# A change to a kernel

A Trainium2 kernel in raw Bass. Each change is traced through the code before it is run; then its result is given, and at the end why.

## The inputs

From the reference program:

~~~python
D_MODEL = 1024
BATCH = 1
SEQ = 512
DEPTH = 1
N_MEM = 256
A_HEADS = 8
HEAD_DIM = 64
A_WIDTH = A_HEADS * HEAD_DIM
IDX_HEADS = 4
IDX_DIM = 64
TOPK_MAX = 256
Q_BLOCK = 128
B_GROUPS = 8
B_WIDTH = D_MODEL - A_WIDTH
CONV_B_WIDTH = 31
MIX_WIDTH = A_WIDTH + B_WIDTH
ROPE_THETA = 500000.0
ROT_DIM = HEAD_DIM // 4
CROSS_HEADS = 4
CROSS_HEAD_DIM = D_MODEL // CROSS_HEADS
D_FF = 2816
FFN_CONV_WIDTH = 3
EPS = 1e-6
IN_SPLITS = (A_WIDTH, HEAD_DIM, HEAD_DIM, IDX_HEADS * IDX_DIM, IDX_DIM, IDX_HEADS, 2 * B_WIDTH)
IN_COLS = sum(IN_SPLITS)
CHUNK = 64
MIX_WIDTH_2 = D_MODEL
LRU_WIDTH = MIX_WIDTH_2 // 2
ATT_WIDTH = MIX_WIDTH_2 - LRU_WIDTH
LRU_BLOCKS = 8
LRU_BLOCK_W = LRU_WIDTH // LRU_BLOCKS
CONV_W = 4
LRU_C = 8.0
ATT_HEADS = 8
ATT_HEAD_DIM = ATT_WIDTH // ATT_HEADS
D_FF_2 = -(-8 * D_MODEL // (3 * 256)) * 256
IN_COLS_2 = 2 * LRU_WIDTH + 3 * ATT_WIDTH
_drawn_inputs = setup_inputs
def setup_inputs(seed=0):
    out = dict(first_inputs(seed))
    for name, value in second_inputs(seed + 1).items():
        if name != "x":
            out[name + "_2"] = value
    return out
def setup_inputs(seed=0):
    import zlib
    import numpy as np
    out = dict(_drawn_inputs(seed))
    spreads = {}
    factors = {'norm_mix_g': 2.844,
     'ln_b_g': 3.506,
     'ln_b_b': 3.075,
     'norm_cross_g': 8.0,
     'norm_mem_g': 8.0,
     'norm_ffn_g': 3.397,
     'ffn_conv_b': 4.715,
     'b_rg_2': 50.956,
     'b_ig_2': 27.656}
    for name, (base, spread) in spreads.items():
        noise = np.random.default_rng([zlib.crc32(name.encode()), seed]).standard_normal(out[name].shape)
        drawn = base * np.exp(spread * noise) if base else spread * noise
        out[name] = __import__('jax').numpy.asarray(drawn.astype(out[name].dtype))
    for name, factor in factors.items():
        out[name] = (out[name] * factor).astype(out[name].dtype)
    return out
~~~

## The kernel

This version passes the check below. Parts that the changes do not touch are left out, as marked.

~~~python
import numpy as np
import concourse.bass as bass
from concourse import mybir
# ... lines 4 to 9 stand in the diff
P = 128
T = 512
QB = T // P
D = 1024
KB = D // P
F = 2816
FB = F // P
FH = FB // 2
HALF = 64
A_HEADS = 8
IDX_HEADS = 4
# ... lines 21 to 32 left out
GEMMS = (("in", 16), ("kc", 8), ("vc", 8), ("out", 8), ("qc", 8), ("oc", 8), ("ffn", 2 * FB),
         ("down", 16), ("in2", 20), ("out2", 8), ("ffn2", 2 * FB), ("down2", 16))
CHUNK, TILE = {}, {}
_c = _t = 0
for _name, _n in GEMMS:
    CHUNK[_name], TILE[_name] = _c, _t
# ... lines 39 to 54 left out
        self.eng, self.sem, self.at = eng, sem, 0
# ... lines 56 to 60 left out
    def then(self, ins):
        self.step(ins)
        self.settle()
# ... lines 64 to 69 left out
def build(nc, w8, w11, xT, memT, mem, positions, params, blockdiag, out):
    ctx = ExitStack()
    with ctx:
        def sb(name, shape, dt=F32, where=ctx):
            return where.enter_context(nc.sbuf_tensor(name, shape, dt))
        def sem(name):
            return ctx.enter_context(nc.semaphore(name))
        sb("to_2048", [P, 224])
        weights_raw = sb("weights_raw", [P, 2, FH * P + P])
        weights_high = sb("weights_high", [P, 2, FH * P + P], F32R)
        weights_low = sb("weights_low", [P, 2, FH * P + P], F32R)
        residual = sb("residual", [P, KB, T])
        a_high = sb("a_high", [P, KB, T], F32R)
        a_low = sb("a_low", [P, KB, T], F32R)
        par = sb("par", [P, 336])
        small = sb("small", [P, 96])
        ident = sb("ident", [P, P])
        ones = sb("ones", [P, P])
        rotate = sb("rotate", [P, P])
# ... lines 89 to 95 stand in the diff
        def col(name, n=0, width=1):
            c = PCOL[name]
            return par[:, c + n:c + n + width]
        def dcol(name, n):
            return par[:, bass.ds(PCOL[name] + n, 1)]
        eps = small[:, 0:1]
        tok_sum = small[:, 1:7]
        tok_root = small[:, 7:13]
        tok_factor = small[:, 13:19]
# ... lines 105 to 119 left out
        vc = sb("vc", [P, MB, D], where=s12)
# ... lines 121 to 166 left out
        h_high = sb("h_high", [P, FB, T], F32R, s3)
        h_low = sb("h_low", [P, FB, T], F32R, s3)
        gated = sb("gated", [P, 528], where=s3)
        work = sb("work", [P, 2, T], where=s3)
        y_tok = sb("y_tok", [P, QB, D], where=s3)
# ... lines 172 to 191 left out
        acc = ctx.enter_context(nc.psum_tensor("acc", [P, 2, T], F32))
        aux = [ctx.enter_context(nc.psum_tensor(f"aux{i}", [P, T], F32)) for i in range(6)]
        chunk_landed = [sem("chunk_landed0"), sem("chunk_landed1")]
        weight_high = sem("weight_high")
        weight_low = sem("weight_low")
# ... lines 197 to 201 left out
        summed = sem("summed")
        sums_ready = sem("sums_ready")
        root_ready = sem("root_ready")
# ... lines 205 to 208 left out
        consts_ready = sem("consts_ready")
# ... lines 210 to 296 left out
        breaks = sem("breaks")
        taken = sem("taken")
        takenT = sem("takenT")
        takenT_ready = sem("takenT_ready")
        stick_heads = sem("stick_heads")
        att_out = sem("att_out")
# ... lines 303 to 311 stand in the diff
        SQ = {"out": 0, "wo": 8, "down": 16, "ylru": 32, "yatt": 36, "out2": 40, "down2": 48}
# ... lines 313 to 318 stand in the diff
        CONV = [(n, k) for n in (2, 3) for k in range(TAPS)] + [(1, k) for k in range(SHARED_TAPS, TAPS)]
        INDEX = [(qb, 2 * half + i) for half in range(2) for qb in range(1, QB) for i in range(2)]
        def adds_before(i):
            return sum(k > 0 for _, k in PRODUCTS[:i])
        FIRST_PLAN = [("tile", 0, 0, KB), ("tile", 1, 0, KB), ("tile", 2, 0, 4), ("sum",), ("key_turn", 0),
                      ("spread",), ("wi",), ("query_turn", 0), ("key", 0), ("query", 0), ("tile", 2, 4, KB),
# ... lines 325 to 328 left out
        FIRST_PLAN += [("causal",), ("glu_scale", 0)]
# ... lines 330 to 451 left out
        def _(sp):
            def load(m, s, src, cols):
                sp.wait_ge(weight_low, 2 * m + s - 1)
                sp.dma_start(weights_raw[:, s, 0:cols], src).then_inc(chunk_landed[s], 16)
            sp.dma_start(weights_raw[:, 0, 0:KB * P], w8[0]).then_inc(chunk_landed[0], 16)
            for k in range(KB):
                if k == 2:
                    sp.dma_start(weights_raw[:, 1, 0:KB * P], w8[1]).then_inc(chunk_landed[1], 16)
                sp.dma_start(residual[:, k], xT[:, k]).then_inc(x_in[k], 16)
# ... lines 461 to 467 left out
            with sp.Fori(0, 8) as m:
                for s in range(2):
                    load(m + CHUNK["down"] // 2, s,
                         w11[bass.ds(2 * m + s, 1)].rearrange("a p n -> (a p) n"), FH * P)
            with sp.Fori(CHUNK["in2"] // 2, CHUNK["down2"] // 2) as m:
                for s in range(2):
                    load(m, s, w8_chunk(2 * m + s - 16), KB * P)
            with sp.Fori(0, 8) as m:
                for s in range(2):
                    load(m + CHUNK["down2"] // 2, s,
                         w11[bass.ds(2 * m + s + 16, 1)].rearrange("a p n -> (a p) n"), FH * P)
            for tt in range(QB):
                sp.wait_ge(out_ready, tt + 1)
                sp.dma_start(out[tt * P:(tt + 1) * P, :], y_tok[:, tt]).then_inc(stored, 16)
            sp.wait_ge(stored, 16 * QB)
        @block.gpsimd
        def _(pool):
            made = [0]
            def then(ins):
                made[0] += 1
                ins.then_inc(consts_ready, 1)
                pool.wait_ge(consts_ready, made[0])
            g = nc.gpsimd
            then(g.memset(ident[:], 0.0))
            then(g.affine_select(out=ident[:], in_=ident[:], compare_op=ALU.not_equal, fill=1.0, base=0,
                                 pattern=[[-1, P]], channel_multiplier=1))
# ... lines 494 to 500 stand in the diff
                                 fill=-1.0, base=-8, pattern=[[-HALF, 2], [-1, 8]], channel_multiplier=1))
            then(g.affine_select(out=heads[:, :, 8:16], in_=heads[:, :, 8:16], compare_op=ALU.not_equal,
                                 fill=1.0, base=0, pattern=[[-HALF, 2], [-1, 8]], channel_multiplier=1))
            copies = twice[:].rearrange("p (a b) -> p a b", b=HALF)
            then(g.affine_select(out=copies, in_=copies, compare_op=ALU.not_equal, fill=1.0, base=0,
                                 pattern=[[0, 2], [-1, HALF]], channel_multiplier=1))
            both = rotate_twice[:].rearrange("p (a b) -> p a b", b=HALF)
            then(g.affine_select(out=both[:, :, 0:8], in_=both[:, :, 0:8], compare_op=ALU.not_equal,
                                 fill=-1.0, base=-8, pattern=[[0, 2], [-1, 8]], channel_multiplier=1))
            then(g.affine_select(out=both[:, :, 8:16], in_=both[:, :, 8:16], compare_op=ALU.not_equal,
                                 fill=1.0, base=0, pattern=[[0, 2], [-1, 8]], channel_multiplier=1))
# ... lines 512 to 517 stand in the diff
                g.tensor_tensor(weights_low[:, s, 0:cols], weights_raw[:, s, 0:cols],
                                weights_high[:, s, 0:cols].bitcast(F32), ALU.subtract
                                ).then_inc(weight_low, 1)
            def lows(first, end, cols):
                with pool.Fori(first // 2, end // 2) as m:
                    for s in range(2):
                        low(m, s, cols)
# ... lines 525 to 528 left out
            for what, *n in FIRST_PLAN:
# ... lines 530 to 532 left out
                elif what == "fill" and n[2] == KB:
# ... lines 534 to 536 left out
                elif what == "mem_scale":
                    for k in range(*n):
                        pool.wait_ge(memT_in, 16)
                        pool.wait_ge(params_in, 16)
                        g.tensor_scalar(mem_raw[:, k], mem_raw[:, k], col("g_mem", k), None, ALU.mult
# ... lines 542 to 547 left out
                elif what == "glu_scale":
                    b, s = j // 2, j % 2
                    pool.wait_ge(row_ready, 1)
                    pool.wait_ge(tile_out[s], TILE["in"] // 2 + 2 + b + 1)
# ... lines 552 to 557 left out
                elif what == "product" and PRODUCTS[j][1] > 0:
# ... lines 559 to 562 left out
                    g.tensor_tensor(conv[:, b], conv[:, b], product[:, j % 2], ALU.add
                                    ).then_inc(last_conv_steps, 1)
            for first, end, cols in ((CHUNK["out"] + 6, CHUNK["down"], KB * P),
                                     (CHUNK["down"], CHUNK["in2"], FH * P),
                                     (CHUNK["in2"], CHUNK["in2"] + 2, KB * P)):
                lows(first, end, cols)
            pool.wait_ge(chunk_done, CHUNK["in2"])
            for b in range(QB):
                g.memset(v2[:, b], 0.0).then_inc(v2_clear, 1)
                low(CHUNK["in2"] // 2 + 1 + b // 2, b % 2, KB * P)
# ... lines 573 to 579 stand in the diff
            own = Steps(act, act_steps)
            act.dma_start(par[:, 0:PCOLS], params).then_inc(params_in, 16)
            act.dma_start(sine[:].bitcast(I32), positions.partition_broadcast(P)).then_inc(positions_in, 16)
            def high(m, s, cols=KB * P):
                act.wait_ge(chunk_landed[s], 16 * (m + 1))
                act.wait_ge(chunk_done, 2 * m + s - 1)
                a.copy(weights_high[:, s, 0:cols], weights_raw[:, s, 0:cols]).then_inc(weight_high, 1)
            def high_next(m, s, cols=KB * P):
                high(m + 1, s, cols)
            def tile_done(m, s):
                act.wait_ge(chunk_done, 2 * m + s + 1)
            def first_high(s):
                act.wait_ge(chunk_landed[s], 16)
                a.copy(weights_high[:, s, 0:KB * P], weights_raw[:, s, 0:KB * P]).then_inc(weight_high, 1)
            def square_x(k):
                if k >= 4:
                    act.wait_ge(x_summed, max(k - 4, 1))
                a.activation(gate[:, k % 4], residual[:, k], ACT.Square).then_inc(x_squared, 1)
            act.wait_ge(consts_ready, 4)
            own.step(a.activation(tok_root[:, 5:6], eps, ACT.Sqrt))
            first_high(0)
            act.wait_ge(params_in, 16)
            for k in range(KB):
                act.wait_ge(x_in[k], 16)
                a.activation(a_high[:, k], residual[:, k], ACT.Copy, scale=col("g_mix", k)
# ... lines 605 to 611 left out
            def tile_ends(n):
# ... lines 613 to 620 left out
                if n < 4:
                    a.copy(dst, acc[:, n % 2]).then_inc(tile_out[n % 2], 1)
                    high_next(n // 2, n % 2)
                else:
                    high_next(n // 2, n % 2)
                    a.copy(dst, acc[:, n % 2]).then_inc(tile_out[n % 2], 1)
            def fill_ends(n):
                q = CHUNK["kc"] + n
                high_next(q // 2, q % 2)
                if n >= KB and n % 4 == 3:
                    act.wait_ge(chunk_done, q + 1)
                    act.wait_ge(mem_factor, 1)
                    for b in range(MB):
                        at_ = (n - KB) // 4 * T
                        a.activation(vc[:, b, at_:at_ + T], acc[:, b], ACT.Copy,
                                     scale=tok_factor[:, QB + b:QB + b + 1]).then_inc(tile_out[b], 1)
# ... lines 637 to 648 left out
            for what, *n in FIRST_PLAN:
# ... lines 650 to 666 left out
                elif what == "mem_high":
                    for k in range(*n):
                        act.wait_ge(mem_scaled, k + 1)
                        a.copy(m_high[:, k], mem_raw[:, k]).then_inc(mem_high, 1)
# ... lines 671 to 678 left out
                elif what == "index":
                    act.wait_ge(index_logits, j + 1)
                    w = (INDEX[j][0] + 1) * P
                    a.activation(aux[j % 4][:, 0:w], aux[j % 4][:, 0:w], ACT.Relu,
                                 scale=HALF ** -0.5 * IDX_HEADS ** -0.5).then_inc(rel_ready, 1)
# ... lines 684 to 688 left out
                elif what == "chosen":
                    act.wait_ge(angle_ready, 3)
                    a.activation(sp[:, 0:4], sp[:, 0:4], ACT.Exp, scale=-1.0).then_inc(softplus_exp, 1)
                elif what == "logits":
# ... lines 693 to 699 left out
                    a.activation(prob[:, j % 3, 0:w], masked[:, j % 2, 0:w], ACT.Exp, scale=-1.0,
                                 bias=least[:, j % 2:j % 2 + 1],
                                 accum_out=head_total[qb % 2][:, h:h + 1]).then_inc(prob_raw, 1)
                elif what == "prob":
# ... lines 704 to 707 left out
                    a.copy(probT[:, j % 2, 0:w], turn_bank(what, j)[:, 0:w]).then_inc(probT_ready, 1)
# ... lines 709 to 715 left out
                elif what == "heads":
# ... lines 717 to 719 left out
                    a.copy(att_inverse[:], turn_bank(what, j)[:]).then_inc(inverse_out, 1)
# ... lines 721 to 724 left out
                elif what == "mean":
                    for b in range(4):
                        act.wait_ge(centred, b + 1)
                        a.activation(gate[:, b], conv[:, b], ACT.Square).then_inc(centred_squared, 1)
# ... lines 729 to 732 left out
                elif what == "ln_spread":
                    for b in range(4):
                        act.wait_ge(ln_scaled, b + 1)
                        own.then(a.activation(conv[:, b], conv[:, b], ACT.Silu, scale=col("ln_g", b),
                                              bias=col("ln_b", b)))
                        a.copy(a_high[:, 4 + b], conv[:, b]).then_inc(b_high_ready, 1)
            def take_root(rt, bank, width):
                act.wait_ge(sums_ready, rt + 1)
                a.activation(tok_root[:, 0:QB], bank[:, 0:QB], ACT.Sqrt, scale=1.0 / width, bias=eps
                             ).then_inc(root_ready, 1)
            def residual_tile(m, s, n, sq, op, gain, dst):
                act.wait_ge(tile_out[s], m + 1)
                if sq is not None:
                    act.wait_ge(summed, sq + n)
                    a.activation(square[:], residual[:, bass.ds(n, 1)], ACT.Square
                                 ).then_inc(squared, 1)
                a.activation(dst[:, bass.ds(n, 1)], residual[:, bass.ds(n, 1)], ACT.Copy,
                             scale=dcol(gain, n)).then_inc(operand_high, 1)
# ... lines 751 to 755 left out
            def cross_step(step):
                if step < len(CROSS):
# ... lines 758 to 760 left out
                    a.activation(xprob[:, step % 3], xmasked[:, step % 2], ACT.Exp, scale=-1.0,
                                 bias=least[:, step % 2:step % 2 + 1],
# ... lines 763 to 773 left out
                if j >= 0 and j % QB == QB - 1:
                    h = CROSS[j][0]
                    for d in range(2):
                        act.wait_ge(x_heads_done, 2 * h + d + 1)
                        a.copy(o_high[:, 2 * h + d], aux[4 + d][:]).then_inc(operand_high, 1)
# ... lines 779 to 792 left out
            def ffn(name, dst, last_cols, rt, base_):
                def pair(m, n, first=False, cols=KB * P):
# ... lines 795 to 799 left out
                    else:
                        act.wait_ge(tile_out[0], TILE[name] // 2 + n + 1)
                    a.activation(work[:, 0], work[:, 0], ACT.Silu).then_inc(silu_ready, 1)
                    high_next(m, 1, cols)
                    act.wait_ge(hidden_ready, base_ + n + 1)
                    a.copy(dst[:, bass.ds(n, 1)], work[:, bass.ds(1, 1)]).then_inc(operand_high, 1)
                base = CHUNK[name] // 2
# ... lines 807 to 811 left out
            def down_tile(m, t, s, n, next_cols):
# ... lines 813 to 815 left out
                act.wait_ge(summed, SQ["down"] + 2 * n)
                a.activation(square[:], residual[:, bass.ds(n, 1)], ACT.Square).then_inc(squared, 1)
                a.activation(work[:, bass.ds(0, 1)], residual[:, bass.ds(n, 1)], ACT.Square,
                             scale=dcol("g_final", n)).then_inc(squared, 1)
                a.activation(a_high[:, bass.ds(n, 1)], residual[:, bass.ds(n, 1)], ACT.Copy,
                             scale=both_gains[:, bass.ds(n, 1)]).then_inc(operand_high, 1)
# ... lines 822 to 832 left out
            a.activation(tok_root[:, 0:QB], scaled_sum, ACT.Sqrt, scale=1.0 / D, bias=eps
                         ).then_inc(root_ready, 1)
# ... lines 835 to 838 left out
            def squares(src, n, before_, count, sem_):
                act.wait_ge(sem_, count)
                act.wait_ge(summed, before_)
                a.activation(square[:], src[:, n], ACT.Square).then_inc(squared, 1)
            def high_parts(src, block0):
                for n in range(4):
                    act.wait_ge(y_scaled, block0 + n + 1)
                    a.copy(y_high[:, block0 + n], src[:, n]).then_inc(operand_high, 1)
            def stick_step(step):
                if step % 8 == 3 and step > 3:
                    p = step // 8 - 1
                    act.wait_ge(stick_heads, 8 * (p + 1))
                    a.copy(q2[:, p], aux[4][:]).then_inc(att_out, 1)
                if step < len(STICK):
                    p, qb, sub = STICK[step]
# ... lines 854 to 857 left out
                    a.activation(take[:, step % 3, 0:w], aux[sub][:, 0:w], ACT.Sigmoid,
                                 scale=HALF ** -0.5).then_inc(breaks, 1)
                    if step >= 2:
                        act.wait_ge(taken, step - 1)
                    a.activation(stay[:, step % 2, 0:w], aux[sub][:, 0:w], ACT.Sigmoid,
                                 scale=-HALF ** -0.5).then_inc(breaks, 1)
                j = step - 2
                if 0 <= j < len(STICK):
# ... lines 866 to 869 left out
                    a.copy(takeT[:, j % 2, 0:w], aux[2 + j % 2][:, 0:w]).then_inc(takenT_ready, 1)
            for what, *n in REC_PLAN:
# ... lines 872 to 879 left out
                elif what == "gate":
# ... lines 881 to 884 left out
                    a.activation(gates[:, r], aux[2 + (2 * j + r) % 4][:], ACT.Sigmoid,
                                 bias=col(("b_rg", "b_ig")[r], j)).then_inc(lgates_ready, 1)
# ... lines 887 to 890 left out
                elif what == "turn":
# ... lines 892 to 894 left out
                    for sub in range(2):
                        a.copy(v2[:, :, 2 * j + sub, sub * HALF:(sub + 1) * HALF],
                               blocks[:, :, sub * HALF:(sub + 1) * HALF]).then_inc(v2_out, 1)
                elif what == "root":
                    act.wait_ge(tanh_ready, j + 1)
                    act.wait_ge(tanh_used, j + 1)
                    a.activation(body, body, ACT.Sqrt).then_inc(lroot_ready, 1)
                elif what == "square":
# ... lines 903 to 907 left out
                elif what == "lru_sum":
                    take_root(RT["ylru"], aux[5], 4 * P)
# ... lines 910 to 913 left out
                elif what == "att_sum":
                    take_root(RT["yatt"], aux[5], 4 * P)
                elif what == "att_scale":
                    high_parts(q2, 4)
            for n in range(KB):
                if n % 2:
                    q = CHUNK["out2"] + 4 + n // 2
                    high_next(q // 2, q % 2)
                residual_tile(TILE["out2"] // 2 + 4 + n // 2, n % 2, n, SQ["out2"], OP["out2"], "g_ffn2", a_high)
            ffn("ffn2", h_high, FH * P, RT["out2"], FB)
            def back(n):
# ... lines 925 to 937 stand in the diff
                if n >= 2:
                    act.wait_ge(outT_done, n - 1)
# ... lines 940 to 951 stand in the diff
            own = Steps(dve, dve_steps)
            own.step(v.memset(glu[:, :, 0:TAPS - 1], 0.0))
            own.step(v.memset(kiT[0:HALF, 1], 0.0))
            own.step(v.memset(kT[0:HALF, 1], 0.0))
            own.step(v.memset(v_pad[:, 0, :, HALF:P], 0.0))
# ... lines 957 to 959 left out
            def add_x(j):
# ... lines 961 to 963 left out
                other = square_sum[:] if j > 1 else gate[:, 0]
                v.tensor_tensor(square_sum[:], other, gate[:, j % 4], ALU.add).then_inc(x_summed, 1)
            dve.wait_ge(params_in, 16)
            for k in range(KB):
                dve.wait_ge(x_in[k], 16)
                dve.wait_ge(operand_high, OP["x"] + k + 1)
                v.scalar_tensor_tensor(a_low[:, k], residual[:, k], col("g_mix", k),
# ... lines 971 to 978 left out
            own.then(v.tensor_scalar(sine[:], cosine[:], col("freq"), None, ALU.mult))
# ... lines 980 to 992 left out
            def rope(t, plain, table, bank):
# ... lines 994 to 997 left out
                v.tensor_tensor(t, t, bank, ALU.add).then_inc(roped, 1)
# ... lines 999 to 1034 left out
            for what, *n in FIRST_PLAN:
                j = n[0] if n else 0
                if what == "sum":
                    dve.wait_ge(token_root, 1)
                    v.reciprocal(tok_factor[:, 0:QB], tok_root[:, 0:QB]).then_inc(x_factor, 1)
# ... lines 1040 to 1053 left out
                elif what == "v":
                    dve.wait_ge(v_done, 1)
                    blocks = aux[5][:].rearrange("p (b f) -> p b f", f=P)
                    for sub in range(2):
                        v.tensor_tensor(v_pad[:, sub, :, sub * HALF:(sub + 1) * HALF], blocks[:, :, HALF:P],
                                        by_token(tok_factor, HALF), ALU.mult).then_inc(v_out, 1)
# ... lines 1060 to 1095 left out
                elif what == "mem_root":
                    dve.wait_ge(mem_root, 1)
                    v.reciprocal(tok_factor[:, QB:QB + MB], tok_root[:, QB:QB + MB]).then_inc(mem_factor, 1)
# ... lines 1099 to 1106 left out
                elif what == "logits":
# ... lines 1108 to 1115 left out
                    v.tensor_tensor_reduce(out=masked[:, j % 2, 0:w], in0=aux[h % 2][:, 0:w], in1=mask,
                                           scale=-HALF ** -0.5, scalar=3e38, op0=ALU.add, op1=ALU.min,
# ... lines 1118 to 1121 left out
                elif what == "total":
# ... lines 1123 to 1125 left out
                    v.reciprocal(head_inverse, head_total[j % 2]).then_inc(inverse_ready, 1)
# ... lines 1127 to 1138 left out
                elif what == "mean":
                    dve.wait_ge(mean_ready, 1)
                    for b in range(4):
                        v.scalar_tensor_tensor(conv[:, b], aux[5][:], -1.0 / (4 * P), conv[:, b], ALU.mult,
                                               ALU.add).then_inc(centred, 1)
                elif what == "variance":
                    dve.wait_ge(ln_root, 1)
                    v.reciprocal(tok_factor[:, 0:QB], tok_root[:, 0:QB]).then_inc(ln_factor, 1)
# ... lines 1147 to 1162 left out
            def token_factor(rt):
                dve.wait_ge(root_ready, rt + 1)
                v.reciprocal(tok_factor[:, 0:QB], tok_root[:, 0:QB]).then_inc(factor_ready, 1)
# ... lines 1166 to 1174 left out
            def add_squares(count, total_, squares, to=None):
                dve.wait_ge(squared, count)
                v.tensor_tensor(total_ if to is None else to, total_, squares, ALU.add).then_inc(summed, 1)
# ... lines 1178 to 1181 left out
            def second_half(name, to, gain, dst_high, dst_low):
                own.then(v.memset(aux[5][:], 0.0))
                for n in range(KB):
# ... lines 1185 to 1191 left out
                    dve.wait_ge(summed, SQ[to] + n + 1)
# ... lines 1193 to 1231 left out
            def ffn(name, dst_high, dst_low, op, base, taps):
                def pair(i):
# ... lines 1234 to 1238 left out
                    if taps:
# ... lines 1240 to 1245 left out
                        v.scalar_tensor_tensor(work[:, 0], gated[:, 0:T], dcol("fconv_w", c), work[:, 0],
                                               ALU.mult, ALU.add).then_inc(gate_ready, 1)
                    dve.wait_ge(chunk_done, CHUNK[name] + 2 * i + 2)
                    v.tensor_tensor(work[:, 1], acc[:, 1], row_factor[:], ALU.mult).then_inc(tile_out[1], 1)
                    dve.wait_ge(tile_out[1], t + 1)
                    dve.wait_ge(silu_ready, base + i + 1)
                    v.tensor_tensor(work[:, 1], work[:, 1], work[:, 0], ALU.mult).then_inc(hidden_ready, 1)
                    dve.wait_ge(hidden_ready, base + i + 1)
# ... lines 1254 to 1276 left out
            def down(i):
                for s in range(2):
# ... lines 1279 to 1283 left out
                    dve.wait_ge(summed, SQ["down"] + 2 * n + 2)
            own.run(0, KB // 2, 0, down)
            dve.wait_ge(root_ready, RT["down"] + 1)
            v.reciprocal(first_factor, tok_root[:, 0:QB]).then_inc(factor_ready, 1)
            dve.wait_ge(factor_ready, RT["down"] + 1)
            dve.wait_ge(sums_ready, RT["down"] + 2)
            own.then(v.tensor_tensor(scaled_sum, aux[1][:, 0:QB], first_factor, ALU.mult))
            v.tensor_tensor(scaled_sum, scaled_sum, first_factor, ALU.mult).then_inc(rescaled, 1)
            dve.wait_ge(root_ready, RT["down"] + 2)
# ... lines 1293 to 1295 left out
            dve.wait_ge(factor_spread, RT["down"] + 2)
# ... lines 1297 to 1300 left out
            def out_of(n, dst):
                dve.wait_ge(chunk_done, CHUNK["in2"] + n + 1)
                v.tensor_tensor(dst, acc[:, n % 2], row_factor[:], ALU.mult).then_inc(tile_out[n % 2], 1)
                dve.wait_ge(tile_out[n % 2], TILE["in2"] // 2 + n // 2 + 1)
# ... lines 1305 to 1315 left out
            def stick_step(step):
                if step >= len(STICK):
                    return
                p, qb, sub = STICK[step]
# ... lines 1320 to 1324 left out
                back = stay[:, i, 0:w][:, ::-1]
# ... lines 1326 to 1328 left out
            for what, *n in REC_PLAN:
# ... lines 1330 to 1358 left out
                elif what == "before":
                    dve.wait_ge(tanh_ready, j + 1)
                    v.tensor_scalar(inverse_sum[:, j], body, 1.0, None, ALU.add).then_inc(tanh_used, 1)
# ... lines 1362 to 1384 left out
                elif what == "square":
                    at_ = squares_before(what, j) + 1
                    add_squares(at_, square_sum[:], square[:])
                    dve.wait_ge(summed, at_)
# ... lines 1389 to 1393 left out
                elif what == "lru_spread":
                    token_factor(RT["ylru"])
                elif what == "att_spread":
                    token_factor(RT["yatt"])
                elif what == "lru_scale":
                    scale_parts(RT["ylru"], lru_gate, "g_lru")
                elif what == "lru_low":
                    low_parts(lru_gate, OP["ylru"], 0)
                elif what == "att_square":
                    if j < 3:
                        at_ = squares_before(what, j) + 1
                        add_squares(at_, xc[:, 0], square[:])
                        dve.wait_ge(summed, at_)
                elif what == "att_scale":
                    dve.wait_ge(sums_ready, RT["yatt"] + 1)
                    v.memset(small[:, 95:96], 0.0).then_inc(summed, 1)
                    dve.wait_ge(factor_spread, RT["yatt"] + 1)
                    for n in range(5):
                        if n < 4:
                            v.scalar_tensor_tensor(q2[:, n], q2[:, n], col("g_att", n), aux[5][:], ALU.mult,
                                                   ALU.mult).then_inc(y_scaled, 1)
                        if n:
                            dve.wait_ge(operand_high, OP["yatt"] + n)
                            v.tensor_tensor(y_low[:, 3 + n], q2[:, n - 1], y_high[:, 3 + n].bitcast(F32),
                                            ALU.subtract).then_inc(operand_low, 1)
            second_half("out2", "out2", "g_ffn2", a_high, a_low)
# ... lines 1420 to 1435 stand in the diff
            A = (a_high, a_low)
            B = (b_high, b_low)
            M = (m_high, m_low)
            O = (o_high, o_low)
            Y = (y_high, y_low)
            H = (h_high, h_low)
            def chunk(m, s, blocks, bank, operand, k0=0, start=True, stop=True, ready=None, cols=T,
                      first=0, opens=0, closes=None):
                pe.wait_ge(weight_low, 2 * m + s + 1)
                high, low = operand
                closes = (FH if blocks == FH else KB) - 1 if closes is None else closes
                for k in range(first, blocks):
                    if ready is not None:
                        pe.wait_ge(operand_low, ready + k + 1)
                    wide = slice(k * P, (k + 1) * P)
                    passes = ((weights_high, high), (weights_high, low), (weights_low, high))
                    for n, (w, x_) in enumerate(passes):
                        last = t_.matmul(acc[:, bank, 0:cols], w[:, s, wide], x_[:, k0 + k, 0:cols],
# ... lines 1454 to 1457 left out
            def free(bank, t):
                pe.wait_ge(tile_out[bank], t)
            def gemm_pair(name, i, operand, cols=T):
                m, t = CHUNK[name] // 2 + i, TILE[name] // 2 + i
# ... lines 1462 to 1464 left out
            def gemm(name, pairs, operand, ready=None, sums=None, spreads=None, cols=T):
                m, t = CHUNK[name] // 2, TILE[name] // 2
                free(0, t)
                chunk(m, 0, KB, 0, operand, ready=ready, cols=cols)
                if sums:
                    sums()
                free(1, t)
                chunk(m, 1, SPREAD, 1, operand, cols=cols)
                if spreads:
                    spreads()
                chunk(m, 1, KB, 1, operand, cols=cols, first=SPREAD)
                if pairs > 1:
                    with pe.Fori(1, pairs) as i:
                        gemm_pair(name, i, operand, cols=cols)
            def sum_features(count, src, bank):
                pe.wait_ge(summed, count)
                for tt in range(QB):
                    last = t_.matmul(bank[:, tt:tt + 1], src[:, tt * P:(tt + 1) * P],
                                     ones[:, 0:1], start=True, stop=True)
                last.then_inc(sums_ready, 1)
            def spread(factor, bank):
                for tt in range(QB):
                    last = t_.transpose(bank[:, tt * P:(tt + 1) * P],
                                        factor[:, tt:tt + 1].broadcast_to([P, P]), ident[:])
                return last
            def spread_factor(rt, bank):
                pe.wait_ge(factor_ready, rt + 1)
                spread(tok_factor, bank).then_inc(factor_spread, 1)
# ... lines 1493 to 1499 stand in the diff
                    pe.wait_ge(weight_high, s + 1)
                    pe.wait_ge(operand_high, OP["x"] + k + 1)
                    t_.matmul(acc[:, s], weights_high[:, s, k * P:(k + 1) * P], a_high[:, k], start=k == 0,
                              stop=False)
                for k in range(KB):
                    pe.wait_ge(operand_low, OP["x"] + k + 1)
                    for s in range(2):
                        t_.matmul(acc[:, s], weights_high[:, s, k * P:(k + 1) * P], a_low[:, k], start=False,
                                  stop=False)
                for s in range(2):
                    pe.wait_ge(weight_low, s + 1)
                    for k in range(KB):
                        last = t_.matmul(acc[:, s], weights_low[:, s, k * P:(k + 1) * P], a_high[:, k],
                                         start=False, stop=k == KB - 1)
                    last.then_inc(chunk_done, 1)
            def in_tile(n, k, end):
                m, s = n // 2, n % 2
                if k == 0:
                    free(s, m)
                chunk(m, s, end, s, A, first=k)
            def blocks_of(src, bank):
                for b in range(QB):
                    last = t_.transpose(bank[:, b * P:(b + 1) * P], src[:, b * P:(b + 1) * P], ident[:])
                return last
            def memory(n, k, end):
# ... lines 1525 to 1536 left out
                pe.wait_ge(weight_low, q + 1)
                i = k // 4
                for b in range(MB):
                    rows, wide = slice(b * P, (b + 1) * P), slice(i * T, (i + 1) * T)
# ... lines 1541 to 1555 left out
            def half_tile(name, kind, c, t, k0, end, operand, block0, sem_, before_):
# ... lines 1557 to 1559 left out
                pe.wait_ge(weight_low, q + 1)
                high, low = operand
                for k in range(k0, end):
                    pe.wait_ge(sem_, before_(k))
                    wide = slice((4 * t + k) * P, (4 * t + k + 1) * P)
# ... lines 1565 to 1570 left out
            for what, *n in FIRST_PLAN:
# ... lines 1572 to 1583 left out
                elif what == "spread":
                    pe.wait_ge(x_factor, 1)
                    spread(tok_factor, aux[5]).then_inc(x_spread, 1)
# ... lines 1587 to 1672 left out
                elif what == "ln_spread":
                    pe.wait_ge(ln_factor, 1)
                    spread(tok_factor, aux[5]).then_inc(ln_spread, 1)
# ... lines 1676 to 1680 left out
            def cross_step(step):
                if step < len(CROSS):
                    h, qb = CROSS[step]
                    if qb == 0:
                        for s in range(2):
                            pe.wait_ge(tile_out[s], TILE["qc"] // 2 + h + 1)
# ... lines 1687 to 1740 left out
            def down(name, n, t, s, ready=None, between=None):
                m = CHUNK[name] // 2 + n
                free(s, t)
                for half in range(2):
                    chunk(m, half, FH, s, H, k0=half * FH, start=half == 0, stop=half == 1,
                          ready=None if ready is None else ready + half * FH)
                    if between and half == 0:
                        between()
            def down_gemm(name, ready, after=None):
                for s in range(2):
                    down(name, s, TILE[name] // 2, s, ready=ready if s == 0 else None)
                with pe.Fori(1, KB // 2) as i:
                    for s in range(2):
                        down(name, 2 * i + s, TILE[name] // 2 + i, s)
            down_gemm("down", OP["h"])
            def two_sums():
                sum_features(SQ["down"] + 2 * KB, square_sum[:], aux[0])
                sum_features(SQ["down"] + 2 * KB, work[:, 1], aux[1])
            def two_factors():
                pe.wait_ge(factor_ready, RT["down"] + 2)
                spread(first_factor, aux[1]).then_inc(factor_spread, 1)
                spread(tok_factor, aux[0]).then_inc(factor_spread, 1)
            gemm("in2", 1, A, OP["down"], sums=two_sums, spreads=two_factors)
            def in2_tile(n, k, end):
                m, s = CHUNK["in2"] // 2 + n // 2, n % 2
                if k == 0:
                    free(s, TILE["in2"] // 2 + n // 2)
                chunk(m, s, end, s, A, first=k)
            def out2_half(kind, c, t, k0, end):
# ... lines 1770 to 1775 stand in the diff
                    if step % 8 == 0:
                        pe.wait_ge(v2_out, 2 * (p + 1))
                        for n in (9 + 3 * p, 10 + 3 * p):
                            pe.wait_ge(tile_out[n % 2], TILE["in2"] // 2 + n // 2 + 1)
                    if step >= 2:
                        pe.wait_ge(breaks, 2 * (step - 1))
# ... lines 1782 to 1788 stand in the diff
                    pe.wait_ge(taken, j + 1)
                    if j >= 2:
                        pe.wait_ge(takenT_ready, j - 1)
                    for b in range(STICK[j][1] + 1):
                        last = t_.transpose(aux[2 + j % 2][:, b * P:(b + 1) * P],
                                            take[:, j % 3, b * P:(b + 1) * P], ident[:])
                    last.then_inc(takenT, 1)
                j = step - 3
                if 0 <= j < len(STICK):
                    p, qb, sub = STICK[j]
# ... lines 1799 to 1801 left out
                    for b in range(qb + 1):
                        last = t_.matmul(aux[4][:, qb * P:(qb + 1) * P], v2[:, b, 2 * p + sub],
                                         takeT[:, j % 2, b * P:(b + 1) * P],
                                         start=sub == 0 and b == 0, stop=sub == 1 and b == qb)
                    last.then_inc(stick_heads, 1)
            for what, *n in REC_PLAN:
# ... lines 1808 to 1810 left out
                elif what == "half":
# ... lines 1812 to 1819 left out
                elif what == "turn":
                    pe.wait_ge(tile_out[j % 2], TILE["in2"] // 2 + (8 + 3 * j) // 2 + 1)
# ... lines 1822 to 1836 left out
                elif what == "lru_spread":
                    spread_factor(RT["ylru"], aux[5])
                elif what == "att_spread":
                    spread_factor(RT["yatt"], aux[5])
                elif what == "att_sum":
                    pe.wait_ge(v2_out, 8)
                    pe.wait_ge(squared, squares_before("att_square", 3) + 1)
                    pe.wait_ge(summed, squares_before("att_square", 3))
                    for tt in range(QB):
                        span = slice(tt * P, (tt + 1) * P)
                        t_.matmul(aux[5][:, tt:tt + 1], xc[:, 0, span], ones[:, 0:1], start=True, stop=False)
                        last = t_.matmul(aux[5][:, tt:tt + 1], square[:, span], ones[:, 0:1], start=False,
# ... lines 1849 to 1856 left out
            gemm("ffn2", FB, A, OP["out2"],
                 sums=lambda: sum_features(SQ["out2"] + KB, square_sum[:], aux[0]),
                 spreads=lambda: spread_factor(RT["out2"], aux[0]))
            def turn_out(n):
                pe.wait_ge(out_scaled, n + 1)
                if n >= 2:
                    pe.wait_ge(outT_out, n - 1)
                for b in range(QB):
# ... lines 1865 to 1879 stand in the diff
    return cut.reshape(len(starts), rows, P, width).transpose(0, 2, 1, 3).reshape(len(starts), P, -1)
def _row_pairs(w):
    cut = w.reshape(4, 2, P, 2, T)
    return cut.transpose(3, 0, 2, 1, 4).reshape(8, P, -1)
def _columns(v):
# ... lines 1885 to 1906 left out
        both = np.stack([_column_blocks(gate, every), _column_blocks(up, every)], 1)
# ... lines 1908 to 1949 left out
~~~

## The check

Each version is built for the chip and then run in the instruction-level simulator with its race detector on. The run must end, and the outputs must be finite and agree with the reference within bounds. A version can fail by a data race, a semaphore race, a deadlock, NaN or inf, wrong values, a read of memory that it has not written, or a refusal by the build. The simulator fills memory that was never written with NaN and refuses most reads of bytes that still belong to an earlier tile.

## Change 1, to the kernel above

~~~diff
--- before.py
+++ after.py
@@ -4,6 +4,7 @@
 from contextlib import ExitStack
 F32 = mybir.dt.float32
 F32R = mybir.dt.float32r
+BF16 = mybir.dt.bfloat16
 I32 = mybir.dt.int32
 ALU = mybir.AluOpType
 ACT = mybir.ActivationFunctionType
@@ -89,7 +90,8 @@
         twice = sb("twice", [P, P])
         rotate_twice = sb("rotate_twice", [P, P])
         causal = sb("causal", [P, P])
-        strict = sb("strict", [P, P])
+        strict = sb("strict", [P, P], BF16)
+        ident16 = sb("ident16", [P, P], BF16)
         row_factor = sb("row_factor", [P, T])
         square = sb("square", [P, T])
         square_sum = sb("square_sum", [P, T])
@@ -303,9 +305,16 @@
         out_scaled = sem("out_scaled")
         outT_done = sem("outT_done")
         outT_out = sem("outT_out")
-        out_sums = sem("out_sums")
         out_ready = sem("out_ready")
         stored = sem("stored")
+        last_done = sem("last_done")
+        last_out = sem("last_out")
+        last_squared = sem("last_squared")
+        last_gained = sem("last_gained")
+        last_turned = sem("last_turned")
+        last_back = sem("last_back")
+        last_sums = sem("last_sums")
+        last_root = sem("last_root")
         OP = {"x": 0, "a": 8, "out": 12, "oc": 20, "wo": 28, "h": 36,
               "down": 58, "ylru": 66, "yatt": 70, "out2": 74, "h2": 82}
         HALVES = {"out": 0, "oc": 8, "out2": 16}
@@ -313,6 +322,7 @@
         RT = {"out": 0, "wo": 1, "down": 2, "ylru": 4, "yatt": 5, "out2": 6, "down2": 7}
         DSA = [(qb, h) for qb in range(QB) for h in range(A_HEADS)]
         CROSS = [(h, qb) for h in range(X_HEADS) for qb in range(QB)]
+        LAST = [slice(h * T // 2, (h + 1) * T // 2) for h in range(2)]
         STICK = [(p, qb, sub) for p in range(4) for qb in range(QB) for sub in range(2)]
         SHARED_TAPS = 9
         PRODUCTS = [(1, k) for k in range(SHARED_TAPS)] + [(0, k) for k in range(TAPS)]
@@ -494,7 +504,7 @@
             then(g.memset(eps, EPS))
             then(g.memset(half_pi, float(np.pi / 2)))
             then(g.memset(ones[:], 1.0))
-            for t in (rotate, twice, rotate_twice, causal, strict):
+            for t in (rotate, twice, rotate_twice, causal, strict, ident16):
                 then(g.memset(t[:], 0.0))
             heads = rotate[:].rearrange("p (a b) -> p a b", b=HALF)
             then(g.affine_select(out=heads[:, :, 0:8], in_=heads[:, :, 0:8], compare_op=ALU.not_equal,
@@ -512,6 +522,8 @@
             then(g.affine_select(out=causal[:], in_=causal[:], compare_op=ALU.is_ge, fill=NEG, base=0,
                                  pattern=[[-1, P]], channel_multiplier=1))
             then(g.affine_select(out=strict[:], in_=strict[:], compare_op=ALU.is_gt, fill=NEG, base=0,
+                                 pattern=[[-1, P]], channel_multiplier=1))
+            then(g.affine_select(out=ident16[:], in_=ident16[:], compare_op=ALU.not_equal, fill=1.0, base=0,
                                  pattern=[[-1, P]], channel_multiplier=1))
             def low(m, s, cols):
                 pool.wait_ge(weight_high, 2 * m + s + 1)
@@ -573,7 +585,7 @@
             for first, end, cols in ((CHUNK["in2"] + 6, CHUNK["down2"], KB * P),
                                      (CHUNK["down2"], CHUNKS, FH * P)):
                 lows(first, end, cols)
-        NCONST = 17
+        NCONST = 19
         @block.scalar
         def _(act):
             a = nc.scalar
@@ -925,13 +937,11 @@
                 act.wait_ge(outT_done, n + 1)
                 a.copy(y_tok[:, :, n * P:(n + 1) * P],
                        aux[2 + n % 2][:].rearrange("p (b f) -> p b f", f=P)).then_inc(outT_out, 1)
-            def last_tile(m, t, s, n, more=True):
-                if more:
-                    high(m + 1, 0, FH * P)
+            def last_tile(m, t, s, n):
+                high(m + 1, 0, FH * P)
                 if n:
                     back(n - 1)
-                if more:
-                    high(m + 1, 1, FH * P)
+                high(m + 1, 1, FH * P)
                 act.wait_ge(tile_out[s], t + 1)
                 act.wait_ge(summed, SQ["down2"] + n)
                 a.activation(square[:], residual[:, bass.ds(n, 1)], ACT.Square).then_inc(squared, 1)
@@ -940,12 +950,22 @@
                 a.activation(work[:, s], residual[:, bass.ds(n, 1)], ACT.Copy,
                              scale=dcol("g_final2", n)).then_inc(out_scaled, 1)
             own.then(a.activation(tok_root[:, QB:QB + 1], eps, ACT.Sqrt))
-            for n in range(KB):
-                last_tile(CHUNK["down2"] // 2 + n, TILE["down2"] // 2 + n // 2, n % 2, n, n < KB - 1)
-            back(KB - 1)
-            act.wait_ge(out_sums, 1)
-            a.activation(tok_root[:, 0:QB], aux[0][:, 0:QB], ACT.Sqrt, scale=1.0 / D, bias=eps
-                         ).then_inc(root_ready, 1)
+            for n in range(KB - 1):
+                last_tile(CHUNK["down2"] // 2 + n, TILE["down2"] // 2 + n // 2, n % 2, n)
+            back(KB - 2)
+            act.wait_ge(summed, SQ["down2"] + KB - 1)
+            act.wait_ge(outT_done, KB - 2)
+            for h, cols in enumerate(LAST):
+                act.wait_ge(last_out, h + 1)
+                a.activation(square[:, cols], residual[:, KB - 1, cols], ACT.Square).then_inc(last_squared, 1)
+                a.activation(work[:, (KB - 1) % 2, cols], residual[:, KB - 1, cols], ACT.Copy,
+                             scale=col("g_final2", KB - 1)).then_inc(last_gained, 1)
+                act.wait_ge(last_turned, h + 1)
+                a.copy(y_tok[:, 2 * h:2 * h + 2, (KB - 1) * P:D],
+                       aux[3][:, cols].rearrange("p (b f) -> p b f", f=P)).then_inc(last_back, 1)
+                act.wait_ge(last_sums, h + 1)
+                a.activation(tok_root[:, 2 * h:2 * h + 2], aux[0][:, 2 * h:2 * h + 2], ACT.Sqrt,
+                             scale=1.0 / D, bias=eps).then_inc(last_root, 1)
         @block.vector
         def _(dve):
             v = nc.vector
@@ -1420,16 +1440,21 @@
             new_factor(RT["out2"])
             ffn("ffn2", h_high, h_low, OP["h2"], FB, False)
             own.then(v.memset(square_sum[:], 0.0))
-            for n in range(KB):
+            for n in range(KB - 1):
                 residual_tile(CHUNK["down2"] + 2 * n + 2, TILE["down2"] // 2 + n // 2, n % 2, n)
                 add_squares(SQ["down2"] + n + 1, square_sum[:], square[:])
                 dve.wait_ge(summed, SQ["down2"] + n + 1)
-            dve.wait_ge(root_ready, RT["down2"] + 1)
-            own.then(v.reciprocal(tok_factor[:, 0:QB], tok_root[:, 0:QB]))
-            dve.wait_ge(outT_out, KB)
-            for tt in range(QB):
-                v.tensor_scalar(y_tok[:, tt], y_tok[:, tt], tok_factor[:, tt:tt + 1], None, ALU.mult
-                                ).then_inc(out_ready, 1)
+            dve.wait_ge(outT_out, KB - 1)
+            for h, cols in enumerate(LAST):
+                dve.wait_ge(last_done, h + 1)
+                v.tensor_tensor(residual[:, KB - 1, cols], acc[:, 1 - h, cols], residual[:, KB - 1, cols],
+                                ALU.add).then_inc(last_out, 1)
+                dve.wait_ge(last_root, h + 1)
+                own.then(v.reciprocal(tok_factor[:, 2 * h:2 * h + 2], tok_root[:, 2 * h:2 * h + 2]))
+                dve.wait_ge(last_back, h + 1)
+                for tt in (2 * h, 2 * h + 1):
+                    v.tensor_scalar(y_tok[:, tt], y_tok[:, tt], tok_factor[:, tt:tt + 1], None, ALU.mult
+                                    ).then_inc(out_ready, 1)
         @block.tensor
         def _(pe):
             t_ = nc.tensor
@@ -1493,7 +1518,7 @@
             pe.wait_ge(consts_ready, 2)
             for _ in range(12):
                 t_.matmul(aux[0][:, 0:P], ident[:], ident[:], start=True, stop=True)
-            pe.wait_ge(consts_ready, NCONST)
+            pe.wait_ge(consts_ready, NCONST - 1)
             def first_tiles():
                 order = [(0, 0), (1, 0), (0, 1), (1, 1)] + [(k, s) for k in range(2, KB) for s in range(2)]
                 for k, s in order:
@@ -1770,6 +1795,7 @@
                 half_tile("out2", kind, c, t, k0, end, Y, 4 * kind, operand_low,
                           lambda k: OP[("ylru", "yatt")[kind]] + k + 1)
             pe.wait_ge(blockdiag_in, 16)
+            pe.wait_ge(consts_ready, NCONST)
             def stick_step(step):
                 if step < len(STICK):
                     p, qb, sub = STICK[step]
@@ -1782,7 +1808,7 @@
                     w, rows = (qb + 1) * P, slice(sub * HALF, (sub + 1) * HALF)
                     t_.matmul(aux[sub][:, 0:w], q2[rows, p, qb * P:(qb + 1) * P], k2[rows, p, 0:w],
                               start=True, stop=False)
-                    t_.matmul(aux[sub][:, w - P:w], ident[:], strict[:], start=False, stop=True
+                    t_.matmul(aux[sub][:, w - P:w], ident16[:], strict[:], start=False, stop=True
                               ).then_inc(sticks, 1)
                 j = step - 2
                 if 0 <= j < len(STICK):
@@ -1865,15 +1891,43 @@
                     last = t_.transpose(aux[2 + n % 2][:, b * P:(b + 1) * P],
                                         work[:, n % 2, b * P:(b + 1) * P], ident[:])
                 last.then_inc(outT_done, 1)
-            for n in range(KB):
+            for n in range(KB - 1):
                 down("down2", n, TILE["down2"] // 2 + n // 2, n % 2, ready=OP["h2"] if n == 0 else None,
                      between=(lambda: turn_out(n - 1)) if n else None)
-            turn_out(KB - 1)
-            pe.wait_ge(summed, SQ["down2"] + KB)
-            for tt in range(QB):
-                last = t_.matmul(aux[0][:, tt:tt + 1], square_sum[:, tt * P:(tt + 1) * P], ones[:, 0:1],
-                                 start=True, stop=True)
-            last.then_inc(out_sums, 1)
+            def last_rows(h):
+                pe.wait_ge(summed, SQ["down2"] + KB - 1)
+                pe.wait_ge(last_squared, h + 1)
+                for tt in (2 * h, 2 * h + 1):
+                    t_.matmul(aux[0][:, tt:tt + 1], square_sum[:, tt * P:(tt + 1) * P], ones[:, 0:1],
+                              start=True, stop=False)
+                    last = t_.matmul(aux[0][:, tt:tt + 1], square[:, tt * P:(tt + 1) * P], ones[:, 0:1],
+                                     start=False, stop=True)
+                last.then_inc(last_sums, 1)
+                pe.wait_ge(last_gained, h + 1)
+                pe.wait_ge(outT_out, KB - 2)
+                for tt in (2 * h, 2 * h + 1):
+                    last = t_.transpose(aux[3][:, tt * P:(tt + 1) * P], work[:, (KB - 1) % 2, tt * P:(tt + 1) * P],
+                                        ident[:])
+                last.then_inc(last_turned, 1)
+            m = CHUNK["down2"] // 2 + KB - 1
+            for h, cols in enumerate(LAST):
+                free(1 - h, TILE["down2"] // 2 + (KB - 1) // 2 + h)
+                for half in range(2):
+                    pe.wait_ge(weight_low, 2 * m + half + 1)
+                    for k in range(FH):
+                        wide = slice(k * P, (k + 1) * P)
+                        for i, (w, x_) in enumerate(((weights_high, h_high), (weights_high, h_low),
+                                                     (weights_low, h_high))):
+                            last = t_.matmul(acc[:, 1 - h, cols], w[:, half, wide], x_[:, half * FH + k, cols],
+                                             start=half == 0 and k == 0 and i == 0,
+                                             stop=half == 1 and k == FH - 1 and i == 2)
+                    if half == 0:
+                        if h:
+                            last_rows(0)
+                        else:
+                            turn_out(KB - 2)
+                last.then_inc(last_done, 1)
+            last_rows(1)
 def _column_blocks(w, starts, width=P):
     rows = w.shape[0] // P
     cut = np.stack([w[:, s:s + width] for s in starts])
~~~

### Trace

1. The hunks, in order.
 - A `BF16` name.
 - `strict` becomes bf16 and `ident16` [128,128] bf16 is added.
 - Semaphore `out_sums` goes; eight `last_*` semaphores come.
 - `LAST` is two column slices, 0:256 and 256:512.
 - Pool memsets `ident16` and runs an `affine_select` on it; `NCONST` goes 17 to 19.
 - ACT: `last_tile` loses `more` and runs n=0..6. Tile 7 becomes two half-column passes over `square`, `work[:, 1]`, `y_tok`, `tok_root`, aux[3] and aux[0].
 - DVE: seven `residual_tile` trips, then two halves reading acc bank `1 - h`.
 - PE: start wait `NCONST - 1`, a wait for `NCONST` before the stick steps, the mask matmul on `ident16`, and tile 7 written out with `last_rows`.

2. Constants: do the counts agree? Two for `ident`, then `eps`, `half_pi` and `ones` give 5. Six memsets give 11, two for `heads` 13, `copies` 14, two for `both` 16, causal 17, strict 18, ident16 19. The old list gives 17, the old constant. PE passes its first wait at 18, with all but the `ident16` select complete, since `then` waits after each. `pe.wait_ge(consts_ready, NCONST)` stands before `stick_step`, the only printed reader of `ident16`. ACT's `consts_ready, 4` still covers `eps`, the third item.

3. Is the bf16 mask legal and exact enough? Both operands of `t_.matmul(aux[sub][:, w - P:w], ident16[:], strict[:], start=False, stop=True` are bf16. The output stays fp32 PSUM, adding to columns the preceding fp32 matmul set with `start=True`. The identity selects one entry, so only the rounding of `NEG` changes, and it feeds a sigmoid. A `NEG` that overflowed bf16 would give 0 times inf, but its definition is in left-out lines, so no fault can be shown there. SBUF: `strict` frees 256 bytes per partition and `ident16` takes 256, so the total is level.

4. Does dropping `more` alter weight hand-over? Trip n calls `high(m + 1, s, FH * P)`; n=6 fills the chunks of tile 7. `act.wait_ge(chunk_done, 2 * m + s - 1)` then needs only chunks before tile 7. PE's new loop never raises `chunk_done`. The printed waiters after that are DVE's `CHUNK["down2"] + 2 * n + 2`, ending at n=6 with +14, which tiles 0..6 supply. Pool's lows still run to `CHUNKS`, and `pe.wait_ge(weight_low, 2 * m + half + 1)` covers both slots. Nothing is loaded afterwards, so the h=1 pass may re-read both slots.

5. Are the acc banks free? h=0 takes bank 1 with `free(1, TILE/2 + 3)`: tiles 1, 3 and 5 give three. h=1 takes bank 0 with `free(0, TILE/2 + 4)`: tiles 0, 2, 4 and 6 give four. Each bank starts with one `start` at half 0, k 0, i 0 and closes at half 1, k 10, i 2. Only columns `cols` are written and read. DVE reads bank 1 after `last_done` 1 while PE is writing bank 0. Different banks do not collide, by the Trainium skill's page on PSUM. The h=0 columns are never touched again.

6. `last` in `last.then_inc(last_done, 1)`: could `last_rows` replace it? Its `last` is local, and half 1 reassigns the outer one. Matmuls complete in program order on TensorE, as the Trainium skill's TensorE page says, so the increment covers the group. `h_high` and `h_low` were waited for at tile 0 through `ready=OP["h2"]`, both halves.

7. Transposes of tiles 0..6. PE runs `turn_out(0)` to `turn_out(5)` inside tiles 1..6 and `turn_out(6)` in h=0. ACT runs `back(0)` to `back(5)` in the loop, then `back(6)` as `back(KB - 2)`. Totals: `out_scaled` 7, `outT_done` 7, `outT_out` 7. DVE's `outT_out, KB - 1` is 7. `turn_out(6)` needs `out_scaled` 7 and `outT_out` 5, both supplied before ACT reaches `back(6)`.

8. Buffers ACT overwrites or reads in tile 7.
 - `square`: DVE's tile 6 add reads it; `summed, SQ["down2"] + KB - 1` waits for that add, the seventh.
 - `work[:, 1]`: tile 5's transpose reads it and makes `outT_done` 6, which is `KB - 2`.
 - `residual[:, 7, cols]`: written by DVE under `last_out`, waited for at `h + 1`.
 - `tok_root[:, 0:2]`: its former reader, the out2 reciprocal, precedes on DVE by many waited steps.
 In the second half each write goes to columns disjoint from the first half's.

9. aux[3] and aux[0] in `last_rows`. aux[3] last held tile 5, copied by `back(5)` as `outT_out` 6; the wait is `KB - 2`, so 6. `turn_out(6)` uses aux[2]. aux[0] was last the out2 spread, consumed before ffn2's hidden blocks existed. For h=1, PE writes the banks ACT read for h=0, so an order is needed. DVE waits `last_root` 1 and `last_back` 1 before `last_out` 2. ACT waits `last_out` 2 before raising `last_squared` 2 and `last_gained` 2. PE waits for those two before its respective writes. The chain closes both banks.

10. The sums. Columns 0 and 1 each open and close before the next opens, so one `start` clears no open group; the same holds for columns 2 and 3. `square_sum` holds tiles 0..6 at `SQ + 7`, and `square` adds tile 7, which makes eight blocks. Nothing is counted twice.

11. Deadlock, run by hand. PE h=0 half 0, `turn_out(6)`, half 1, `last_done` 1. DVE adds and raises `last_out` 1. ACT squares, applies the gain and waits `last_turned` 1. PE in h=1, after half 0, meets `last_squared` 1 and `last_gained` 1, raising `last_sums` 1 and `last_turned` 1. ACT raises `last_back` 1 and `last_root` 1. DVE takes the reciprocal, scales rows 0 and 1, then waits `last_done` 2, which PE reaches with no further wait on DVE. ACT does h=1 and PE's closing `last_rows(1)` follows. The wheel turns to the end.

12. Output. `y_tok[:, 2h:2h+2, 896:1024]` is [128,2,128], matching aux[3] `cols` split into two blocks of 128. DVE scales rows 2h and 2h+1 after `last_back` h+1 and the settled reciprocal, so the per-partition operand is not stale. ACT's h=1 copy touches rows 2 and 3 only. `out_ready` rises to 4 in tt order, and SP's waits 1..4 match.

13. Removed pieces: `out_sums`, and the `root_ready` increment for `RT["down2"]` with its only printed wait, go together. Each new semaphore has one incrementing engine.

14. Weighing: no fault was found. The riskiest new access is PE's h=1 write into aux[0] and aux[3] beside ACT's h=0 reads, closed by `dve.wait_ge(last_root, h + 1)` and `dve.wait_ge(last_back, h + 1)` ahead of the second `last_out`. What remains is the unprinted `NEG` and left-out lines. The forecast is a pass.

Verdict before the run: it passes the check (chance of passing: 90 in 100).

### Result

The version passed the check. It also gave the right result on a Trainium2 chip.

## Why change 1 passed

A near version failed with a data race:

~~~text
PsumBankConflict: PSUM bank conflict (core 0): DVE READ(acc) and the earlier PE WRITE(acc) both use PSUM bank 1, partitions 0-31, and nothing orders them: the earlier instruction is PE instruction #5807 and engine DVE is only synchronized with PE instructions through #5788.
Prior Instruction I-8990 :  PE Matmult out=[dt.float32@acc_set+768:[[1024, 128], [1, 256]]] in=[dt.float32r@h_high_set+3328:[[11264, 128], [1, 256]], dt.float32r@weights_high_set+768:[[3072, 128], [1, 128]]] start_tensor_calc=False stop_tensor_calc=False tile_size=(128, 128) tile_position=(0, 0) 
[cut]
~~~

From that version to this one:

~~~diff
--- before.py
+++ after.py
@@ -1448,5 +1448,5 @@
             for h, cols in enumerate(LAST):
                 dve.wait_ge(last_done, h + 1)
-                v.tensor_tensor(residual[:, KB - 1, cols], acc[:, (KB - 1) % 2, cols], residual[:, KB - 1, cols],
+                v.tensor_tensor(residual[:, KB - 1, cols], acc[:, 1 - h, cols], residual[:, KB - 1, cols],
                                 ALU.add).then_inc(last_out, 1)
                 dve.wait_ge(last_root, h + 1)
@@ -1910,7 +1910,7 @@
                                         ident[:])
                 last.then_inc(last_turned, 1)
-            s, m = (KB - 1) % 2, CHUNK["down2"] // 2 + KB - 1
-            free(s, TILE["down2"] // 2 + (KB - 1) // 2)
+            m = CHUNK["down2"] // 2 + KB - 1
             for h, cols in enumerate(LAST):
+                free(1 - h, TILE["down2"] // 2 + (KB - 1) // 2 + h)
                 for half in range(2):
                     pe.wait_ge(weight_low, 2 * m + half + 1)
@@ -1919,5 +1919,5 @@
                         for i, (w, x_) in enumerate(((weights_high, h_high), (weights_high, h_low),
                                                      (weights_low, h_high))):
-                            last = t_.matmul(acc[:, s, cols], w[:, half, wide], x_[:, half * FH + k, cols],
+                            last = t_.matmul(acc[:, 1 - h, cols], w[:, half, wide], x_[:, half * FH + k, cols],
                                              start=half == 0 and k == 0 and i == 0,
                                              stop=half == 1 and k == FH - 1 and i == 2)
~~~

The easiest place to break is DVE reading the first finished half of tile 7 while PE is already accumulating the second. Both halves together fill only one bank's columns, so disjoint columns alone protect nothing. `acc[:, 1 - h, cols]`, on both the PE and the DVE side, puts half 0 in bank 1 and half 1 in bank 0. `free(1 - h, TILE["down2"] // 2 + (KB - 1) // 2 + h)` waits for three releases of bank 1 and four of bank 0, which tiles 1, 3, 5 and 0, 2, 4, 6 supply.

The near version kept both halves in `(KB - 1) % 2`, bank 1. Its message shows the second half: the PE output at `acc_set+768` is bank 1 plus 256 columns, with operands `h_high_set+3328` (6·512 + 256) and `weights_high_set+768` (k = 6, slot 0). DVE was synchronized only through #5788, and #5807 is 19 later. That fits six full k of three passes plus one, so #5788 is likely the matmul that raised `last_done` for half 0.

The deciding rule comes from the message and from the Trainium skill's PSUM page: two engines conflict on one bank and quadrant even at different columns.

The trace in hindsight. The forecast was right. Step 5 decided it: different banks for the two halves, with `free` counts three and four that recount correctly. Step 14 ranked the aux[0] and aux[3] reuse as riskier, whereas the near version broke on acc; step 5 had already closed that. Step 2's "first wait" is a slip of wording, since `pe.wait_ge(consts_ready, 2)` comes before the wait for 18, and nothing rests on it. The `NEG` rounding in step 3 and the older users of `tok_root` in step 8 and aux[0] in step 9 rested on left-out lines; the pass settles all three for the simulator, and the chip run gave the right result.

To carry over. When an output tile is split into column halves so that one half is drained while PE accumulates the other, check that the halves lie in different PSUM banks and that each bank's release count is waited for; disjoint columns of one bank still conflict.
